# A change to a kernel

A Trainium2 kernel in raw Bass. Each change is traced through the code before it is run; then its result is given, and at the end why.

## The inputs

From the reference program:

~~~python
D_MODEL = 2048
BATCH = 1
SEQ = 256
DEPTH = 1
N_MIXERS = 3
EPS = 1e-6
SB_HEADS = 16
SB_HEAD_DIM = D_MODEL // SB_HEADS
SB_WIDTH = SB_HEADS * SB_HEAD_DIM
Q_BLOCK = 128
GM_CHUNK = 128
GM_GROUPS = 16
GM_WIDTH = D_MODEL
GM_GROUP_DIM = GM_WIDTH // GM_GROUPS
SSD_INNER = 2 * D_MODEL
SSD_HEAD_DIM = 64
SSD_HEADS = SSD_INNER // SSD_HEAD_DIM
SSD_GROUPS = 8
SSD_HPG = SSD_HEADS // SSD_GROUPS
SSD_STATE = 128
SSD_CONV = 4
SSD_CHUNK = 128
SSD_CONV_DIM = SSD_INNER + 2 * SSD_GROUPS * SSD_STATE
SSD_PROJ = SSD_INNER + SSD_CONV_DIM + SSD_HEADS
MLP_HIDDEN = 4 * D_MODEL
N_A = len(range(0, DEPTH, N_MIXERS))
N_B = len(range(1, DEPTH, N_MIXERS))
N_C = len(range(2, DEPTH, N_MIXERS))
DEPTH_2 = 2
MIX = D_MODEL
D_MLA = MIX // 2
D_CONV = MIX - D_MLA
N_HEADS = 8
NOPE_DIM = 128
ROPE_DIM = 64
V_DIM = D_MLA // N_HEADS
QK_DIM = NOPE_DIM + ROPE_DIM
Q_LORA = 512
KV_LORA = 256
ROPE_THETA = 10000.0
CONV_K = 31
_drawn_inputs = setup_inputs
def setup_inputs(seed=0):
    out = dict(first_inputs(seed))
    for name, value in second_inputs(seed + 1).items():
        if name != "x":
            out[name + "_2"] = value
    return out
def setup_inputs(seed=0):
    import zlib
    import numpy as np
    out = dict(_drawn_inputs(seed))
    spreads = {}
    factors = {'norm_mix_g': 3.837,
     'norm_mlp_g': 3.291,
     'sb_q_norm_g': 8.0,
     'sb_k_norm_g': 8.0,
     'ada_b_2': 4.893,
     'norm_g_2': 3.779,
     'q_lat_g_2': 8.0,
     'kv_lat_g_2': 8.0,
     'q_norm_g_2': 8.0,
     'k_norm_g_2': 8.0,
     'glu_b_2': 8.0,
     'dw_b_2': 8.0,
     'conv_ln_g_2': 5.456,
     'conv_ln_b_2': 8.0,
     'b_pw_2': 8.0}
    for name, (base, spread) in spreads.items():
        noise = np.random.default_rng([zlib.crc32(name.encode()), seed]).standard_normal(out[name].shape)
        drawn = base * np.exp(spread * noise) if base else spread * noise
        out[name] = __import__('jax').numpy.asarray(drawn.astype(out[name].dtype))
    for name, factor in factors.items():
        out[name] = (out[name] * factor).astype(out[name].dtype)
    return out
~~~

## The kernel

This version passes the check below. Parts that the changes do not touch are left out, as marked.

~~~python
import numpy as np
import concourse.bass as bass
from concourse import mybir
from collections import defaultdict
from contextlib import ExitStack
F32 = mybir.dt.float32
F32R = mybir.dt.float32r
I32 = mybir.dt.int32
ALU = mybir.AluOpType
ACT = mybir.ActivationFunctionType
AXX = mybir.AxisListType.X
K = 1024
EPS = 1e-6
D = 2048
NR, NH, LA = 5, 4, 3
class Tally:
    def __init__(self, sem, step=1):
        self.sem, self.step, self.n, self.value = sem, step, 0, {}
    def up(self, *name):
        self.n += self.step
        self.value[name] = self.n
        return self.sem, self.step
    def at(self, *name):
        return self.sem, self.value.get(name, 1)
class Banks:
    def __init__(self, P, first, ready, emptied):
        self.P, self.first, self.sem_ready, self.sem_emptied = P, first, ready, emptied
# ... lines 28 to 32 left out
    def ap(self, name):
        return self.P[:, self.first + self.use.get(name, 0) % 4, :]
    def filled(self, name):
        return self.sem_ready[self.use.get(name, 0) % 4], 1
    def ready(self, name):
        n = self.use.get(name, 0)
        return self.sem_ready[n % 4], n // 4 + 1
    def drained(self, name):
        return self.sem_emptied[self.use.get(name, 0) % 4], 1
    def emptied(self, name):
        n = self.use.get(name, 0)
        return self.sem_emptied[n % 4], n // 4 + 1
class Nothing:
    def wait_ge(self, *a, **k):
        return self
# ... lines 48 to 52 left out
        self.first, self.last, self.pair, self.n = first, last, pair, n
        self.halves = g[0] == "z" and c < 4
def build(nc, A, out):
    ctx = ExitStack()
    with ctx:
        sem = lambda n: ctx.enter_context(nc.semaphore(n))
        at = [16512]
        def put(name, shape, dt=F32, off=None):
            size = int(np.prod(shape[1:])) * 4
            if off is None:
                off = at[0]
                at[0] += (size + 31) // 32 * 32
            return nc.alloc_sbuf_tensor_at(name, shape, dt, offset=off)
# ... lines 66 to 69 left out
        oA = at[0]
# ... lines 71 to 76 left out
        FB = put("FB", [128, 4, 512])
        oPB = at[0]
        U0 = put("U0", [128, 2, 512])
        CST = put("CST", [128, 6 * 128 + 32 + 1])
        VC = put("VC", [128, 276])
        DW = put("DW", [128, 2, 8, 31])
        MOD = put("MOD", [128, 2, 48])
# ... lines 84 to 93 left out
        IDN = CST[:, 0:128]
# ... lines 95 to 98 left out
        ONE = CST[:, 640:768]
# ... lines 100 to 120 left out
        SCG = put("SCG", [128, 2, 1024], off=o2 + 8 * K)
        KLH = put("KLH", [128, 2, 256], F32R, off=o2 + 16 * K)
        KLL = put("KLL", [128, 2, 256], F32R, off=o2 + 18 * K)
        KV = put("KV", [128, 2, 512], off=o2 + 20 * K)
        QN = put("QN", [128, 2, 384], off=o2 + 24 * K)
        QR = put("QR", [128, 4, 64], off=o2 + 27 * K)
        KR2 = put("KR2", [128, 4, 64], off=o2 + 28 * K)
        TT = put("TTr", [128, 4, 512], off=o2 + 29 * K)
        SCO = put("SCO", [128, 2, 384], off=o2 + 37 * K)
        PTB = put("PTB", [128, 2, 384], off=o2 + 40 * K)
        KR = put("KR", [128, 2, 64], off=o2 + 43 * K)
        RK = put("RK", [128, 2, 64], off=o2 + 43 * K + 512)
        ULH = put("ULH", [128, 8, 256], F32R, off=oA)
# ... lines 134 to 140 stand in the diff
        NK = put("NK", [128, 2, 256], off=oBL + 4 * K)
        QLH = put("QLH", [128, 4, 256], F32R, off=oBL + 8 * K)
# ... lines 143 to 148 stand in the diff
                 ("q_norm_g_2", 2), ("k_norm_g_2", 2)],
                [("dw_b_2", 16), ("glu_b_2", 32), ("c_2", 16)], [("ada_b_2", 96)]]
        nrow, at_col = [16, 0, 0], [0, 114, 178]
        for g, names in enumerate(rows):
            for name, n in names:
                r = nrow[g]
                src = A[name][:, 0:128] if name in ("q_norm_g_2", "k_norm_g_2") else A[name].rearrange("a (r p) -> (a r) p", p=128)
# ... lines 156 to 158 left out
        late.append((DR[:, :, :], A["dw_w_2"].rearrange("l k c -> k l c"), {}))
        late.append((PI[:, :], A["positions_2"].rearrange("a (t p) -> p (a t)", p=128), {"allow_slow_non_contiguous": True}))
# ... lines 161 to 163 left out
        of = lambda name, n, l: col[name][:, n * l:n * l + n]
        units, done, after, pairs_used, side = [], {}, defaultdict(list), [0, 0], [0]
        opened = {}
        def unit(g, c, src, r0, k0, nk, c0, w, first, last, pair=None):
# ... lines 168 to 223 left out
        L0, zend = [], []
        for l in range(2):
# ... lines 226 to 298 left out
            for i in range(248):
                after[b + 9 + i * 89 // 248].append(("conv", l, i))
# ... lines 301 to 304 left out
            after[s + 2].append(("ln_centre", l))
            after[s + 4].append(("ln_var", l))
            after[s + 5].append(("ln_rstd", l))
            after[s + 6].append(("ln_scale", l))
# ... lines 309 to 317 stand in the diff
        items, step_of, split = [], {}, defaultdict(list)
        for u in range(NU):
            step = u - 2 if u < 3 else max(u - 4, 0)
            items.append(("w", u))
            split[step].append(len(items) - 1)
            while adas and u >= 16 and 192 - len(adas) < 192 * (u - 15) / (first_end - 48):
                nxt = u + 1
                items.append(("a", adas.pop(0)))
# ... lines 326 to 331 stand in the diff
            transfers[i % NR] += 2 if kind == "w" and units[n].halves else 1
            landed.append(16 * transfers[i % NR])
        ada_of = lambda l, pc, kt: 96 * l + 16 * pc + kt
# ... lines 335 to 343 left out
        raw = [sem(f"raw{i}") for i in range(NR)]
        ada_used, w_high, w_low, unit_done = sem("ada_used"), sem("w_high"), sem("w_low"), sem("unit_done")
        pair_emptied = [sem("pair_emptied0"), sem("pair_emptied1")]
# ... lines 347 to 352 stand in the diff
        sq_sum, ms, rstd = tally("square_sums"), tally("mean_square"), tally("rstd")
        x_high, h_high, h_low, n_act, n_dve, scl = tally("x_high"), tally("h_high"), tally("h_low"), tally("norm_act"), tally("norm_dve"), tally("mod_scale")
        qk_sq, qk_ms, qk_done, qk_red = tally("qk_squares"), tally("qk_mean"), tally("qk_normed"), tally("qk_reduced")
        lnexp, tn_mask, a_exp, a_mask, bh_high = tally("sb_log"), tally("sb_neg"), tally("sb_exp"), tally("sb_att"), tally("att_high")
        hid_sq, hid_high, hid_low = tally("hid_square"), tally("hid_high"), tally("hid_low")
        pads, tabs, sig = tally("pads"), tally("tables"), tally("sigmoid")
        lat_sq, lat_ms, lat_r, lat_high = tally("lat_squares"), tally("lat_mean"), tally("lat_rstd"), tally("lat_high")
        kr_sq, kr_ms, kr_rot = tally("krope_squares"), tally("krope_mean"), tally("krope_rotated")
        q_sq, q_ms, q_rstd, q_rot, rot = tally("q_squares"), tally("q_mean"), tally("q_rstd"), tally("q_rotated"), tally("rotating")
# ... lines 362 to 373 stand in the diff
            return pair_emptied[p], n + 1
        def psum(g, c, t, w=512):
            return P[:, 2 * opened[g, c][0] + t, 0:w]
# ... lines 377 to 388 left out
        def tensor_program(e):
            def bank(name):
                n = T.take(name)
                if n >= 4:
                    e.wait_ge(T.sem_emptied[n % 4], n // 4)
                return T.ap(name)
# ... lines 395 to 398 left out
            def x_turn(g, i):
# ... lines 400 to 402 left out
                turn(pb, X, 1, 2 * i + 1).then_inc(*T.filled(("x_turn", g, i)))
            def columns():
# ... lines 405 to 410 left out
                m.then_inc(*T.filled(("columns", 0)))
            def taps():
# ... lines 413 to 418 left out
                m.then_inc(*T.filled(("columns", 1)))
            def ada_sum(l, pc):
                pb = bank(("ada", l, pc))
                e.wait_ge(ada_used, ada_of(l, pc, 15) + 1)
# ... lines 423 to 425 left out
                m.then_inc(*T.filled(("ada", l, pc)))
            def qk_turn(j, kind):
                e.wait_ge(*qk_done.at(j, kind))
                for hp in range(2):
# ... lines 430 to 432 left out
                    m.then_inc(*T.filled(("qk", j, kind, hp)))
            def sb_scores(j, hp):
                for kind in range(2):
                    e.wait_ge(*T.emptied(("qk", j, kind, hp)))
                for h in (2 * hp, 2 * hp + 1):
# ... lines 438 to 440 left out
                    m.then_inc(*T.filled(("z", j, h)))
# ... lines 442 to 467 left out
            def h_turn(l, n):
# ... lines 469 to 472 left out
                turn(pb, N, 1, 2 * n + 1).then_inc(*T.filled(("h", l, n)))
            def glu(l, ct):
# ... lines 475 to 478 left out
                turn(pb, U, 1, 2 + ct % 2).then_inc(*T.filled(("glu", l, ct)))
            def lat_turn(l, c, i):
# ... lines 481 to 484 left out
                turn(pb, src, 1, 2 * i + 1).then_inc(*T.filled(("lat", l, c, i)))
            def att_turn(l, g, which):
                pb = bank(("tt", l, g, which))
                e.wait_ge(*(emptied(("q", l), g), emptied(("k", l), g), q_rot.at(l, g), k_rope.at(l, g))[which])
# ... lines 489 to 493 left out
                m.then_inc(*T.filled(("tt", l, g, which)))
            def att_scores(l, g, h):
# ... lines 496 to 498 left out
                e.wait_ge(*rope_zero.at(0))
# ... lines 500 to 503 left out
                m.then_inc(*T.filled(("sc", l, g, h)))
            def att_flip(l, g, h):
                pb = bank(("pt", l, g, h))
                e.wait_ge(*ex.at(l, g, h))
                for i in range(3):
                    m = e.transpose(pb[:, i * 128:(i + 1) * 128], SCO[:, h, i * 128:(i + 1) * 128], IDN)
                m.then_inc(*T.filled(("pt", l, g, h)))
            def att_out(l, g):
# ... lines 512 to 519 left out
                m.then_inc(*T.filled(("ao", l, g)))
            def att_back(l, g):
# ... lines 522 to 525 left out
                turn(pb, src, 1, 1).then_inc(*T.filled(("ab", l, g)))
            def ln_mean(l):
# ... lines 528 to 531 left out
                m.then_inc(*T.filled(("lnm", l)))
            def ln_var(l):
                pb = bank(("lnv", l))
                for part in range(2):
                    e.wait_ge(*ln_d.at(l, "squares", part))
                    for t in range(2):
                        m = e.matmul(pb[:, t:t + 1], FB[:, 3, part * 256 + t * 128:part * 256 + (t + 1) * 128], ONE[:, 0:1],
                                     start=part == 0 and t == 0, stop=part == 1 and t == 1, skip_group_check=True)
                m.then_inc(*T.filled(("lnv", l)))
            def ln_scale(l):
                pb = bank(("lnr", l))
                e.wait_ge(*ln_p.at(l))
# ... lines 544 to 567 stand in the diff
                elif g == "wo":
                    e.wait_ge(*T.emptied(("av", k // 4, k // 2 % 2)))
                elif g[0] == "m2":
                    e.wait_ge(*hid_low.at(2 * g[1] + k // 4, k // 2 % 2))
# ... lines 572 to 582 left out
            for i in range(4):
                e.matmul(P[:, 3, 0:256], FB[:, 0, 0:128], FB[:, 0, 0:256], start=True, stop=True)
            e.wait_ge(s_gain, 16)
            e.wait_ge(s_idn, 16)
            pb = bank(("mix", 0))
            e.transpose(pb[:, 0:16], VR[0:16, 0, :], CST[0:16, 0:16]).then_inc(*T.filled(("mix", 0)))
            for name, *a in after[-2] + after[-1]:
                if name in tasks:
                    tasks[name](*a)
            for n, u in enumerate(units):
                H, L = low_of[u.g]
# ... lines 594 to 604 stand in the diff
                s = n % NH
                for k in range(u.nk):
                    wh, wl = WH[:, s, k * u.w:(k + 1) * u.w], WL[:, s, k * u.w:(k + 1) * u.w]
                    for t in range(2):
                        o = P[:, 2 * u.pair + t, 0:u.w]
                        xh, xl = H[:, u.k0 + k, t * 128:(t + 1) * 128], L[:, u.k0 + k, t * 128:(t + 1) * 128]
                        e.matmul(o, xh, wh, start=st and k == 0, stop=False)
                        e.matmul(o, xh, wl, start=False, stop=False)
                        m = e.matmul(o, xl, wh, start=False, stop=u.last and k == u.nk - 1)
                m.then_inc(unit_done, 1)
# ... lines 615 to 617 left out
        def scalar_program(e):
            def wait_chunk(g, c):
                e.wait_ge(unit_done, done[g, c] + 1)
            scratch_free = []
            def square_sum(scratch, x, total, tally, *name, scale=1.0):
                if scratch_free:
                    e.wait_ge(*scratch_free.pop())
                e.activation(scratch, x, ACT.Square, scale=scale, accum_out=total).then_inc(*tally.up(*name))
                scratch_free.append(tally.at(*name))
            def x_turn(g, i):
                gain = VC[:, 0:16] if g == "qkv" else col["norm_mlp_g"]
                e.wait_ge(*(T.emptied(("mix", 0)) if g == "qkv" else cols.at("rest")))
                if g == "m1":
                    e.wait_ge(unit_done, done["qkv", 11] + 1)
# ... lines 632 to 655 left out
            def qk_evict(j, kind):
# ... lines 657 to 663 left out
                m.then_inc(pair_emptied[opened["qkv", 3 * j + kind][0]], 1)
            def v_evict(j):
# ... lines 666 to 670 left out
                m.then_inc(pair_emptied[opened["qkv", 3 * j + 2][0]], 1)
# ... lines 672 to 735 left out
            def z_evict(l, c):
                g = ("z", l)
                wait_chunk(g, c)
                drained = (pair_emptied[opened[g, c][0]], 1)
# ... lines 740 to 761 left out
                else:
# ... lines 763 to 765 left out
                    e.activation(dst[:, 1, o:o + 512], psum(g, c, 1), f).then_inc(*drained)
# ... lines 767 to 780 left out
            def q_evict(l, g):
# ... lines 782 to 786 left out
                e.activation(QN[:, 1, :], psum(("q", l), g, 1, 384), ACT.Copy, scale=ST[:, 11:12]).then_inc(pair_emptied[opened[("q", l), g][0]], 1)
# ... lines 788 to 803 left out
            def k_scale(l, g):
                e.wait_ge(*k_nrm.at(l, g))
# ... lines 806 to 809 left out
                m.then_inc(pair_emptied[opened[("k", l), g][0]], 1)
            def att_turn(l, g, which):
# ... lines 812 to 815 left out
                if which == 0:
                    e.activation(TT[:, 0, :], T.ap(name), ACT.Copy, scale=GQ[:, 1 + l:2 + l]).then_inc(*T.drained(name))
                else:
                    e.activation(TT[0:n, which, :], T.ap(name)[0:n, :], ACT.Copy).then_inc(*T.drained(name))
            def att_scores(l, g, h):
                m, r = ST[:, 44 + 2 * h:46 + 2 * h], ST[:, 28 + h:31 + h]
                e.wait_ge(*mx.at(l, g, h))
                e.activation(SCO[:, h, 0:128], SCO[:, h, 0:128], ACT.Exp, scale=r[:, 0:1], bias=m[:, 0:1], accum_out=ST[:, 48 + 2 * h:49 + 2 * h])
                e.activation(SCO[:, h, 128:384], SCO[:, h, 128:384], ACT.Exp, scale=r[:, 2:3], bias=m[:, 1:2],
                             accum_out=ST[:, 49 + 2 * h:50 + 2 * h]).then_inc(*ex.up(l, g, h))
            def att_flip(l, g, h):
# ... lines 827 to 829 left out
                e.activation(PTB[:, h, :], T.ap(("pt", l, g, h))[:, 0:384], ACT.Copy).then_inc(*T.drained(("pt", l, g, h)))
            def att_back(l, g):
                e.wait_ge(*T.ready(("ab", l, g)))
                e.activation(flat(BH[:, 2 * g:2 * g + 2, :]), T.ap(("ab", l, g)), ACT.Copy).then_inc(*o_high.up(l, g))
            def ln_centre(l):
# ... lines 835 to 843 stand in the diff
                for i in range(2):
                    ct = 2 * cp + i
                    m = e.activation(SQL[:, cp, i * 256:(i + 1) * 256], CA[:, ct, :], ACT.Silu, scale=lg[:, ct:ct + 1], bias=lb[:, ct:ct + 1])
                m.then_inc(*ul_high.up(l, cp, "silu"))
                e.wait_ge(unit_done, zend[l])
                e.wait_ge(*ul_high.at(l, cp, "silu"))
                e.activation(flat(ULH[:, 2 * cp:2 * cp + 2, :]), SQL[:, cp, :], ACT.Copy).then_inc(*ul_high.up(l, cp))
            def gate_act(l):
# ... lines 852 to 860 stand in the diff
                e.activation(flat(BH[:, kt:kt + 2, :]), T.ap(("pt2", l, c, i)), ACT.Copy).then_inc(*p_high.up(l, c, i))
# ... lines 862 to 869 stand in the diff
                    if kind == "w":
                        size = units[n].nk * units[n].w
                        e.wait_ge(raw[i % NR], landed[i])
                        if n >= NH:
                            e.wait_ge(unit_done, n - NH + 1)
                        e.activation(WH[:, n % NH, 0:size], RAW[:, i % NR, 0:size], ACT.Copy).then_inc(w_high, 1)
            e.dma_start(CST[:, 0:128], A["consts"][:, 0:128]).then_inc(s_idn, 16)
            e.dma_start(VR[0:16, 0, :], A["norm_mix_g"].rearrange("a (r p) -> (a r) p", p=128)).then_inc(s_gain, 16)
            e.dma_start(CST[:, 128:801], A["consts"][:, 128:801]).then_inc(s_cst, 16)
# ... lines 879 to 884 left out
        def vector_program(e):
# ... lines 886 to 889 left out
            def scaled_low(L, H, pb, gain, kt, name):
                for k in range(2):
                    m = fma(L[:, kt + k, :], pb[:, k * 256:(k + 1) * 256], gain[:, kt + k:kt + k + 1], H[:, kt + k, :].bitcast(F32), ALU.mult, ALU.subtract)
                m.then_inc(*T.drained(name))
# ... lines 894 to 898 left out
            def x_add(g, c):
                e.wait_ge(unit_done, done[g, c] + 1)
# ... lines 901 to 903 left out
                m.then_inc(pair_emptied[opened[g, c][0]], 1)
            def rms(g):
                for c in range(4):
                    e.wait_ge(*sq_sum.at(g, c, 1))
                e.tensor_reduce(ST[:, 72:74], ST[:, 64:72].rearrange("p (a b) -> p a b", b=4), AXX, ALU.add).then_inc(*ms.up(g, "sum"))
                e.wait_ge(*ms.at(g, "sum"))
                e.tensor_scalar(ST[:, 72:74], ST[:, 72:74], 1.0 / D, EPS, ALU.mult, ALU.add).then_inc(*ms.up(g))
            def columns():
# ... lines 912 to 915 left out
                e.tensor_copy(VC[:, 178:274], pb[:, 256:352]).then_inc(*T.drained(("columns", 0)))
                e.wait_ge(*T.emptied(("columns", 0)))
                e.tensor_scalar(GQ[:, 0:1], col["sb_q_norm_g"], 128.0 ** -0.5, None, ALU.mult).then_inc(*cols.up("rest"))
                e.tensor_tensor(GQ[:, 1:3], col["q_norm_g_2"], col["k_norm_g_2"], ALU.mult).then_inc(*cols.up("gq"))
            def taps():
                e.wait_ge(*T.ready(("columns", 1)))
                e.wait_ge(s_cst, 16)
                e.tensor_copy(DW[:, :, :, :].rearrange("p a b c -> p (a b c)"), T.ap(("columns", 1))[:, 0:496]).then_inc(*T.drained(("columns", 1)))
# ... lines 924 to 929 left out
                chain(e.tensor_scalar(kk, kk, 12582912.0, None, ALU.add), "up")
# ... lines 931 to 943 left out
            def ada_sum(l, pc):
                name, o = ("ada", l, pc), 8 * pc
                e.wait_ge(*T.ready(name))
                e.tensor_tensor(MOD[:, l, o:o + 8], T.ap(name)[:, 0:8], col["ada_b_2"][:, 48 * l + o:48 * l + o + 8], ALU.add).then_inc(*T.drained(name))
            def qk_norm(j, kind):
                o = 8 + 24 * kind
                e.wait_ge(*qk_sq.at(j, kind))
                e.tensor_reduce(ST[:, o:o + 8], SQ[:, :].rearrange("p (a d) -> p a d", d=128), AXX, ALU.add).then_inc(*qk_red.up(j, kind))
                e.wait_ge(*qk_red.at(j, kind))
                e.tensor_scalar(ST[:, o + 8:o + 16], ST[:, o:o + 8], 1.0 / 128, EPS, ALU.mult, ALU.add).then_inc(*qk_ms.up(j, kind))
            def sb_scores(j, hp):
                for h in (2 * hp, 2 * hp + 1):
# ... lines 956 to 960 left out
                    fma(TN[:, h, :], z, 0.0, TL[:, h, :], ALU.max, ALU.add).then_inc(*T.drained(("z", j, h)))
            def sb_sums(j, hp):
                for h in (2 * hp, 2 * hp + 1):
                    e.wait_ge(*T.ready(("sum", j, h)))
                    e.wait_ge(*T.emptied(("z", j, h)))
                    e.tensor_tensor(TA[:, h, :], T.ap(("sum", j, h))[:, 0:384], TA[:, h, :], ALU.add).then_inc(*T.drained(("sum", j, h)))
            def sb_out(j, hp):
                kt = 4 * j + 2 * hp
                e.wait_ge(*bh_high.at(j, hp))
                low(flat(BL[:, kt:kt + 2, :]), T.ap(("av", j, hp)), flat(BH[:, kt:kt + 2, :])).then_inc(*T.drained(("av", j, hp)))
            def hid_turn(c, i):
                kt = 8 * (c // 2 % 2) + 4 * (c % 2) + 2 * i
                e.wait_ge(*hid_high.at(c, i))
                low(flat(BL[:, kt:kt + 2, :]), FB[:, (2 * c + i) % 2, :], flat(BH[:, kt:kt + 2, :])).then_inc(*hid_low.up(c, i))
            def mod_scale(l):
                for pc in (2, 3):
                    e.wait_ge(*T.emptied(("ada", l, pc)))
                e.wait_ge(unit_done, L0[l])
                fma(SCL[:, :], MOD[:, l, 16:32], 1.0, of("norm_g_2", 16, l), ALU.add, ALU.mult).then_inc(*scl.up(l))
            def x_norm(l, j):
                if j == 0:
                    e.wait_ge(*rstd.at(("m2", 7) if l == 0 else ("o", 0)))
                    e.wait_ge(*scl.at(l))
                e.tensor_scalar(N[:, 0, j * 512:(j + 1) * 512], X[:, 0, j * 512:(j + 1) * 512], ST[:, 74:75], None, ALU.mult).then_inc(*n_dve.up(l, j))
            def h_turn(l, n):
                name = ("h", l, n)
                if n % 2 == 0:
# ... lines 988 to 990 left out
                    for i in range(2):
                        kt = 2 * n + i
                        m = e.tensor_scalar(FB[:, n % 4, i * 256:(i + 1) * 256], T.ap(name)[:, i * 256:(i + 1) * 256],
                                            SCL[:, kt:kt + 1], MOD[:, l, kt:kt + 1], ALU.mult, ALU.add)
                    m.then_inc(*T.drained(name))
            def h_low_(l, n):
                e.wait_ge(*h_high.at(l, n))
                low(flat(AL[:, 2 * n:2 * n + 2, :]), FB[:, n % 4, :], flat(AH[:, 2 * n:2 * n + 2, :])).then_inc(*h_low.up(l, n))
            def pads_(l):
                e.wait_ge(*T.ready(("h", l, 7)))
                e.memset(UT[:, :, 0:30], 0.0).then_inc(*pads.up(l))
                if l == 0:
                    e.memset(TT[64:128, 2:4, :], 0.0).then_inc(*rope_zero.up(0))
            def rope_tables(l):
                e.wait_ge(*angle_a.at("cos"))
                e.wait_ge(s_late, 16 * len(late))
                if l:
                    e.wait_ge(*rot.at(l - 1, 3, 1))
# ... lines 1009 to 1012 left out
            def rotate(o, x, tab, n, name, turned):
# ... lines 1014 to 1018 left out
                e.tensor_tensor(tm[0], x2, tb[1], ALU.mult).then_inc(*rot.up(*name, 0))
                e.tensor_tensor(o2_, x2, tb[2], ALU.mult)
                e.tensor_tensor(tm[1], x1, tb[3], ALU.mult).then_inc(*rot.up(*name, 1))
                e.wait_ge(*rot.at(*name, 0))
                e.tensor_tensor(o1, o1, tm[0], ALU.subtract)
                e.wait_ge(*rot.at(*name, 1))
                e.tensor_tensor(o2_, o2_, tm[1], ALU.add).then_inc(*turned)
            def glu(l, ct):
# ... lines 1027 to 1031 left out
                fma(UT[:, ct, 30:286], T.ap(("glu", l, ct))[:, 0:256], bg[:, ct:ct + 1], FB[:, 2, o:o + 256], ALU.add, ALU.mult).then_inc(*T.drained(("glu", l, ct)))
            def z_evict(l, c):
                if c in (4, 5):
                    o, n = (6, 512) if c == 4 else (14, 256)
                    e.wait_ge(*lat_sq.at(l, c, 1))
                    e.tensor_scalar(ST[:, o + 2:o + 4], ST[:, o:o + 2], 1.0 / n, EPS, ALU.mult, ALU.add).then_inc(*lat_ms.up(l, c))
                if c == 5:
                    e.wait_ge(*kr_sq.at(l, 1))
                    e.tensor_scalar(ST[:, 58:60], ST[:, 56:58], 1.0 / 192, EPS, ALU.mult, ALU.add).then_inc(*kr_ms.up(l))
# ... lines 1041 to 1047 left out
            def q_rope(l, g):
                e.wait_ge(*q_sq.at(l, g, 3))
                e.tensor_scalar(ST[:, 24:28], ST[:, 20:24], 192.0 * EPS, None, ALU.add).then_inc(*q_ms.up(l, g))
# ... lines 1051 to 1054 left out
            def k_rstd(l, g):
                e.wait_ge(*k_sq.at(l, g, 3))
# ... lines 1057 to 1060 left out
            def k_scale(l, g):
# ... lines 1062 to 1067 left out
                e.tensor_tensor(KR2[:, :, :].rearrange("p (t h) d -> p t h d", t=2),
                                RK[:, :, :].rearrange("p t (h d) -> p t h d", h=1).to_broadcast([128, 2, 2, 64]),
                                ST[:, 40:44].rearrange("p (t h d) -> p t h d", t=2, d=1).to_broadcast([128, 2, 2, 64]), ALU.mult).then_inc(*k_rope.up(l, g))
            def att_scores(l, g, h):
# ... lines 1072 to 1078 left out
                e.tensor_copy(SCO[:, h, 128:256], pb[:, 128:256]).then_inc(*T.drained(name))
                e.wait_ge(*T.emptied(name))
                e.tensor_reduce(m[:, 0:1], SCO[:, h, 0:128], AXX, ALU.max)
                e.tensor_reduce(m[:, 1:2], SCO[:, h, 128:384], AXX, ALU.max).then_inc(*mx.up(l, g, h, "max"))
                e.wait_ge(*mx.at(l, g, h, "max"))
                e.wait_ge(*q_rstd.at(l, g))
                fma(m, m, -1.0, ST[:, 28 + h:31 + h:2], ALU.mult, ALU.mult).then_inc(*mx.up(l, g, h))
            def att_recip(l, g):
                for h in range(2):
                    e.wait_ge(*ex.at(l, g, h))
                e.reciprocal(ST[:, 52:56], ST[:, 48:52]).then_inc(*rcp.up(l, g))
            def att_out(l, g):
                pb, f = T.ap(("ao", l, g)), FB[:, g % 2, :]
                e.wait_ge(*T.ready(("ao", l, g)))
                e.wait_ge(*rcp.at(l, g))
# ... lines 1094 to 1100 left out
                m.then_inc(*T.drained(("ao", l, g)))
            def att_back(l, g):
                e.wait_ge(*o_high.at(l, g))
                low(flat(BL[:, 2 * g:2 * g + 2, :]), T.ap(("ab", l, g)), flat(BH[:, 2 * g:2 * g + 2, :])).then_inc(*T.drained(("ab", l, g)))
            def conv(l, i):
                ct, k = 2 * (i // 62) + i % 2, i % 62 // 2
                x, w = UT[:, ct, k:k + 256], DW[:, l, ct, k:k + 1]
                if k == 0:
                    e.wait_ge(*T.emptied(("glu", l, ct)))
                    e.wait_ge(*T.emptied(("columns", 1)))
                    e.tensor_scalar(CA[:, ct, :], x, w, of("dw_b_2", 8, l)[:, ct:ct + 1], ALU.mult, ALU.add).then_inc(*conv_d.up(l, ct, 0))
                else:
                    e.wait_ge(*conv_d.at(l, ct, k - 1))
                    fma(CA[:, ct, :], x, w, CA[:, ct, :], ALU.mult, ALU.add).then_inc(*conv_d.up(l, ct, k))
            def over_tiles(o, x):
                return e.tensor_reduce(o, x.rearrange("p c n -> p n c"), AXX, ALU.add)
            def ln_sum(l, part):
                for ct in range(4 * part, 4 * part + 4):
                    e.wait_ge(*conv_d.at(l, ct, 30))
                over_tiles(FB[:, 2, part * 256:(part + 1) * 256], CA[:, 4 * part:4 * part + 4, :]).then_inc(*ln_d.up(l, "sum", part))
            def ln_centre(l):
                e.wait_ge(*T.ready(("lnm", l)))
                mean = T.ap(("lnm", l))[:, 0:256].rearrange("p (a n) -> p a n", a=1).to_broadcast([128, 4, 256])
                for i in range(2):
                    ca = CA[:, 4 * i:4 * i + 4, :]
                    fma(ca, mean, -1.0 / 1024, ca, ALU.mult, ALU.add).then_inc(*(T.drained(("lnm", l)) if i else ln_d.up(l, "centred")))
                for i in range(2):
                    e.wait_ge(*ln_a.at(l, 2 * i + 1))
                    sq = SQL[:, 2 * i:2 * i + 2, :].rearrange("p a (c n) -> p (a c) n", c=2)
                    over_tiles(FB[:, 3, i * 256:(i + 1) * 256], sq).then_inc(*ln_d.up(l, "squares", i))
            def ln_rstd(l):
                e.wait_ge(*T.ready(("lnv", l)))
                e.tensor_scalar(ST[:, 76:78], T.ap(("lnv", l))[:, 0:2], 1.0 / 1024, EPS, ALU.mult, ALU.add).then_inc(*T.drained(("lnv", l)))
            def ln_scale(l):
                e.wait_ge(*T.ready(("lnr", l)))
                rstd = T.ap(("lnr", l))[:, 0:256].rearrange("p (a n) -> p a n", a=1).to_broadcast([128, 4, 256])
                for i in range(2):
                    ca = CA[:, 4 * i:4 * i + 4, :]
                    e.tensor_tensor(ca, ca, rstd, ALU.mult).then_inc(*(T.drained(("lnr", l)) if i else ln_d.up(l, "normed")))
            def ln_act(l, cp):
                e.wait_ge(*ul_high.at(l, cp))
                low(flat(ULL[:, 2 * cp:2 * cp + 2, :]), SQL[:, cp, :], flat(ULH[:, 2 * cp:2 * cp + 2, :])).then_inc(*ul_low.up(l, cp))
            def p_evict(l, c):
                e.wait_ge(unit_done, done[("p", l), c] + 1)
# ... lines 1145 to 1153 stand in the diff
                low(flat(BL[:, kt:kt + 2, :]), T.ap(("pt2", l, c, i)), flat(BH[:, kt:kt + 2, :])).then_inc(*T.drained(("pt2", l, c, i)))
# ... lines 1155 to 1161 stand in the diff
                    e.wait_ge(*x_mid.at(l, c - 1, 1))
                for t in range(2):
                    m = e.tensor_tensor(FB[:, t, :], psum(g, c, t), G[:, c * 512:(c + 1) * 512], ALU.mult)
                m.then_inc(pair_emptied[opened[g, c][0]], 1)
                e.wait_ge(*emptied(g, c))
                for t in range(2):
                    o = X[:, t, c * 512:(c + 1) * 512]
                    e.tensor_tensor(o, o, FB[:, t, :], ALU.add).then_inc(*(x_done if part else x_mid).up(l, c, t))
            tasks = dict(x_turn=x_turn, x_add=x_add, rms=rms, columns=columns, taps=taps, ada_sum=ada_sum, qk_norm=qk_norm, sb_scores=sb_scores, sb_sums=sb_sums,
                         sb_out=sb_out, hid_turn=hid_turn, mod_scale=mod_scale, x_norm=x_norm, h_turn=h_turn, h_low=h_low_, pads=pads_, rope_tables=rope_tables,
                         glu=glu, z_evict=z_evict, lat_turn=lat_turn, q_rope=q_rope, k_rstd=k_rstd, k_scale=k_scale,
                         att_scores=att_scores, att_recip=att_recip, att_out=att_out, att_back=att_back, conv=conv, ln_sum=ln_sum, ln_centre=ln_centre,
                         ln_rstd=ln_rstd, ln_scale=ln_scale, ln_act=ln_act, p_evict=p_evict, p_turn=p_turn, o_add=o_add)
            def lows(step):
                for i in split[step]:
# ... lines 1177 to 1182 left out
                    else:
                        l, pc, kt = n
                        acc = ACC2[:, (6 * l + pc) % 2, :]
                        e.wait_ge(raw[i % NR], landed[i])
                        if kt == 0:
                            e.wait_ge(*c_act.at(0))
                            q = 6 * l + pc - 2
                            if q >= 0:
                                e.wait_ge(*T.ready(("ada", q // 6, q % 6)))
                            e.tensor_scalar(acc, r, CC[:, 0:1], None, ALU.mult).then_inc(ada_used, 1)
                        else:
                            e.wait_ge(ada_used, ada_of(l, pc, kt))
                            fma(acc, r, CC[:, kt:kt + 1], acc, ALU.mult, ALU.add).then_inc(ada_used, 1)
            e.memset(FB[:, 0, 0:256], 0.0).then_inc(warm, 1)
            e.wait_ge(*T.ready(("mix", 0)))
            e.tensor_copy(VC[:, 0:16], T.ap(("mix", 0))[:, 0:16]).then_inc(*T.drained(("mix", 0)))
# ... lines 1199 to 1203 left out
        def pool_program(e):
# ... lines 1205 to 1211 left out
            def qk_evict(j, kind):
# ... lines 1213 to 1216 left out
                e.tensor_tensor(SQ[:, :], nat, nat, ALU.mult).then_inc(*qk_sq.up(j, kind))
            def qk_norm(j, kind):
# ... lines 1219 to 1223 left out
                e.tensor_tensor(n8, n8, spread(ST[:, o + 16:o + 24], 8, 128), ALU.mult).then_inc(*qk_done.up(j, kind))
# ... lines 1225 to 1240 left out
            def q_rope(l, g):
                e.wait_ge(*q_ms.at(l, g))
                power(ST[:, 28:32], ST[:, 24:28], 4).then_inc(*q_rstd.up(l, g))
            def k_rstd(l, g):
                e.wait_ge(*k_ms.at(l, g))
                power(ST[:, 40:44], ST[:, 36:40], 4).then_inc(*k_rs.up(l, g))
# ... lines 1247 to 1251 left out
            e.wait_ge(s_cst, 16)
            for step in range(-2, NU):
                for name, *a in after[step]:
                    if name in tasks:
# ... lines 1256 to 1261 stand in the diff
                    before, m = items[i - NR]
                    if before == "w":
                        e.wait_ge(w_low, m + 1)
                    else:
# ... lines 1266 to 1277 left out
                else:
                    l, pc, kt = n
                    dst, src = RAW[:, i % NR, :], A["ada_w_2"][l, kt * 128:(kt + 1) * 128, pc * 1024:(pc + 1) * 1024]
                e.dma_start(dst, src).then_inc(raw[i % NR], 16)
            for c in range(4):
                e.dma_start(X[:, :, c * 512:(c + 1) * 512], x_in[:, :, c * 512:(c + 1) * 512]).then_inc(s_x[c], 16)
                load(c)
# ... lines 1285 to 1290 stand in the diff
                elif i < 12 + len(late):
                    dst, src, k = late[i - 12]
                    e.dma_start(dst, src, **k).then_inc(s_late, 16)
            for c in range(4):
# ... lines 1295 to 1302 left out
        T.n = 0
# ... lines 1304 to 1350 left out
~~~

## The check

Each version is built for the chip and then run in the instruction-level simulator with its race detector on. The run must end, and the outputs must be finite and agree with the reference within bounds. A version can fail by a data race, a semaphore race, a deadlock, NaN or inf, wrong values, a read of memory that it has not written, or a refusal by the build. The simulator fills memory that was never written with NaN and refuses most reads of bytes that still belong to an earlier tile. The race detector takes semaphore waits and drains, with what follows from them, as order. Queue order serves between TensorE's matmuls and transposes, except in the row-tile case below; on another engine it does not order a compute instruction's write after an earlier compute instruction's read, whatever the distance. It also counts as data races, when nothing orders them, two engines on one PSUM bank and 32-partition quadrant, reads included; two matmuls from different row tiles of one tiling mode into one bank and quadrant; and two Pool instructions in which different Q7 cores both read or both write the same 16 partitions, the cores being counted from each operand's start partition. A wait on an engine's compute instruction covers its earlier compute instructions. Most reads of SBUF or PSUM bytes last written under another tensor's name are refused, padding included.

## Change 1, to the kernel above

~~~diff
--- before.py
+++ after.py
@@ -134,7 +134,7 @@
         ULL = put("ULL", [128, 8, 256], F32R, off=oA + 8 * K)
         G = put("G", [128, D], off=oA + 16 * K)
         MP = put("MP", [128, 2, 512], off=oA + 24 * K)
-        BR = put("BR", [1, 1024], off=oA + 28 * K)
+        BR = put("BR", [128, 1024], off=oA + 28 * K)
         U1 = put("U1", [128, 2, 512], off=oBH + 4 * K)
         CA = put("CA", [128, 8, 256], off=oBH + 8 * K)
         NQ = put("NQ", [128, 2, 512], off=oBL)
@@ -143,6 +143,7 @@
         QLL = put("QLL", [128, 4, 256], F32R, off=oBL + 12 * K)
         RT = put("RT", [128, 256], off=oBL + 6 * K + 512)
         P = ctx.enter_context(nc.psum_tensor("P", [128, 8, 512], F32))
+        gates = nc.dram_tensor("gates", (2, D), F32).ap()
         vload, late, col = [], [], {"norm_mix_g": VC[:, 0:16]}
         rows = [[("norm_mlp_g", 16), ("norm_g_2", 32), ("q_lat_g_2", 8), ("kv_lat_g_2", 4),
                  ("conv_ln_g_2", 16), ("conv_ln_b_2", 16), ("sb_q_norm_g", 1), ("sb_k_norm_g", 1),
@@ -309,9 +310,6 @@
             for cp in range(4):
                 after[s + 6 + cp].append(("ln_act", l, cp))
             s = zend[l] - 1
-            after[s].append(("pw_bias", l))
-            for j in range(4):
-                after[s + j].append(("gate_rows", l, j))
             after[s + 9].append(("gate_act", l))
         NU = len(units)
         adas = [(l, pc, kt) for l in range(2) for pc in range(6) for kt in range(16)]
@@ -326,6 +324,8 @@
                 split[nxt - 4].append(len(items) - 1)
                 if items[-1][1][2] == 15:
                     after[nxt - 1].append(("ada_sum", items[-1][1][0], items[-1][1][1]))
+                    if items[-1][1][1] == 5:
+                        after[nxt].append(("gate_row", items[-1][1][0]))
         assert not adas
         landed, transfers = [], [0] * NR
         for i, (kind, n) in enumerate(items):
@@ -347,6 +347,7 @@
         T = Banks(P, 4, [sem(f"bank_ready{i}") for i in range(4)], [sem(f"bank_emptied{i}") for i in range(4)])
         s_idn, s_late, warm = sem("identity_in"), sem("late_vectors_in"), sem("warm_operand")
         s_cst, s_gain, s_vec, s_bias, s_out = sem("consts_in"), sem("gain_in"), sem("vectors_in"), sem("bias_in"), sem("stored")
+        s_row, s_gate = [sem("gate_row0"), sem("gate_row1")], sem("gate_in")
         s_x = [sem(f"x_in{c}") for c in range(4)]
         tally = lambda n: Tally(sem(n))
         cols, c_act, angle_d, angle_a = tally("columns"), tally("c_act"), tally("angle_vec"), tally("angle_sin")
@@ -362,12 +363,12 @@
         k_sq, k_ms, k_rs, k_nrm, k_rope = tally("k_squares"), tally("k_mean"), tally("k_rstd"), tally("k_scale"), tally("k_rope")
         rope_zero = tally("rope_rows_cleared")
         mx, ex, rcp, o_high = tally("score_max"), tally("score_exp"), tally("score_recip"), tally("o_high")
-        conv_d, x_mid = tally("conv"), tally("x_half_added")
+        conv_d, x_mid, p_bias, p_gated = tally("conv"), tally("x_half_added"), tally("p_biased"), tally("p_gated")
         ln_d, ln_a, ln_p, ul_high, ul_low, gact = tally("ln_dve"), tally("ln_square"), tally("ln_rstd"), tally("ul_high"), tally("ul_low"), tally("gate_silu")
         p_high, x_done = tally("p_high"), tally("x_added")
         tallies = [cols, c_act, angle_d, angle_a, sq_sum, ms, rstd, x_high, h_high, h_low, n_act, n_dve, scl, qk_sq, qk_ms, qk_done, qk_red,
                    lnexp, tn_mask, a_exp, a_mask, bh_high, hid_sq, hid_high, hid_low, pads, tabs, sig, lat_sq, lat_ms, lat_r, lat_high,
-                   kr_sq, kr_ms, kr_rot, q_sq, q_ms, q_rstd, q_rot, rot, k_sq, k_ms, k_rs, k_nrm, k_rope, rope_zero, mx, ex, rcp, o_high, conv_d, x_mid,
+                   kr_sq, kr_ms, kr_rot, q_sq, q_ms, q_rstd, q_rot, rot, k_sq, k_ms, k_rs, k_nrm, k_rope, rope_zero, mx, ex, rcp, o_high, conv_d, x_mid, p_bias, p_gated,
                    ln_d, ln_a, ln_p, ul_high, ul_low, gact, p_high, x_done]
         def emptied(g, c):
             p, n = opened[g, c]
@@ -544,24 +545,20 @@
                 for t in range(2):
                     m = e.matmul(pb[:, t * 128:(t + 1) * 128], ST[:, 78 + t:79 + t].to_broadcast([128, 128]), IDN, start=True, stop=True)
                 m.then_inc(*T.filled(("lnr", l)))
-            def gate_rows(l, j):
-                pb = bank(("gate", l, j))
-                if j == 0:
-                    for pc in (4, 5):
-                        e.wait_ge(*T.emptied(("ada", l, pc)))
-                for i in range(4):
-                    gc = MOD[:, l, 32 + 4 * j + i:33 + 4 * j + i].to_broadcast([128, 128])
-                    m = e.matmul(pb[:, i * 128:(i + 1) * 128], gc, IDN, start=True, stop=True)
-                m.then_inc(*T.filled(("gate", l, j)))
+            def gate_row(l):
+                pb = bank(("gate", l))
+                for pc in (4, 5):
+                    e.wait_ge(*T.emptied(("ada", l, pc)))
+                e.transpose(pb[0:16, 0:128], MOD[:, l, 32:48], IDN).then_inc(*T.filled(("gate", l)))
             def p_turn(l, c, i):
                 pb = bank(("pt2", l, c, i))
-                e.wait_ge(*emptied(("p", l), c))
+                e.wait_ge(*p_gated.at(l, c))
                 turn(pb, MP, 0, 2 * i)
                 turn(pb, MP, 1, 2 * i + 1).then_inc(*T.filled(("pt2", l, c, i)))
             tasks = dict(x_turn=x_turn, columns=columns, taps=taps, ada_sum=ada_sum, qk_turn=qk_turn, sb_scores=sb_scores, sb_sums=sb_sums, sb_out=sb_out,
                          hid_turn=hid_turn, h_turn=h_turn, glu=glu, lat_turn=lat_turn, att_turn=att_turn, att_scores=att_scores,
                          att_flip=att_flip, att_out=att_out, att_back=att_back, ln_mean=ln_mean, ln_var=ln_var, ln_scale=ln_scale,
-                         gate_rows=gate_rows, p_turn=p_turn)
+                         gate_row=gate_row, p_turn=p_turn)
             def await_rows(g, k):
                 if g in ("qkv", "m1"):
                     e.wait_ge(*T.emptied(("x_turn", g, k // 2)))
@@ -594,11 +591,6 @@
                 st = u.first
                 if st and u.n:
                     e.wait_ge(pair_emptied[u.pair], u.n)
-                if st and u.g[0] == "p":
-                    e.wait_ge(s_bias, 16 * (u.g[1] + 1))
-                    for t in range(2):
-                        e.matmul(P[:, 2 * u.pair + t, 0:u.w], ONE[0:1, :], BR[0:1, u.c * 512:(u.c + 1) * 512], start=True, stop=False)
-                    st = False
                 if u.c == 0:
                     await_rows(u.g, u.k0)
                 e.wait_ge(w_low, n + 1)
@@ -835,9 +827,6 @@
                 for cp in range(4):
                     e.wait_ge(*(ln_d.at(l, "centred") if cp < 2 else T.emptied(("lnm", l))))
                     e.activation(SQL[:, cp, :], flat(CA[:, 2 * cp:2 * cp + 2, :]), ACT.Square).then_inc(*ln_a.up(l, cp))
-            def pw_bias(l):
-                e.wait_ge(unit_done, zend[l])
-                e.dma_start(BR[0:1, :], A["b_pw_2"][l:l + 1, :]).then_inc(s_bias, 16)
             def ln_act(l, cp):
                 lg, lb = of("conv_ln_g_2", 8, l), of("conv_ln_b_2", 8, l)
                 e.wait_ge(*(ln_d.at(l, "normed") if cp < 2 else T.emptied(("lnr", l))))
@@ -852,9 +841,12 @@
                 e.wait_ge(*emptied(("z", l), 9))
                 g = SCG[:, :, :].rearrange("p t n -> p (t n)")
                 e.activation(g, g, ACT.Silu).then_inc(*gact.up(l))
-            def gate_rows(l, j):
-                e.wait_ge(*T.ready(("gate", l, j)))
-                e.activation(G[:, j * 512:(j + 1) * 512], T.ap(("gate", l, j)), ACT.Copy).then_inc(*T.drained(("gate", l, j)))
+            def gate_row(l):
+                row = FB[0:16, 2, l * 128:(l + 1) * 128]
+                e.wait_ge(*T.ready(("gate", l)))
+                e.activation(row, T.ap(("gate", l))[0:16, 0:128], ACT.Copy).then_inc(*T.drained(("gate", l)))
+                e.wait_ge(*T.emptied(("gate", l)))
+                e.dma_start(gates[l, :].rearrange("(r p) -> r p", p=128), row).then_inc(s_row[l], 16)
             def p_turn(l, c, i):
                 kt = 8 + 4 * c + 2 * i
                 e.wait_ge(*T.ready(("pt2", l, c, i)))
@@ -862,8 +854,8 @@
             tasks = dict(x_turn=x_turn, x_square=x_square, columns=columns, angles=angles, qk_evict=qk_evict, v_evict=v_evict, qk_turn=qk_turn,
                          sb_scores=sb_scores, sb_sums=sb_sums, sb_out=sb_out, hid_evict=hid_evict, hid_turn=hid_turn, x_norm=x_norm, h_turn=h_turn,
                          z_evict=z_evict, glu=glu, lat_turn=lat_turn, q_evict=q_evict, k_evict=k_evict, k_scale=k_scale, att_turn=att_turn, att_scores=att_scores,
-                         att_flip=att_flip, att_back=att_back, ln_centre=ln_centre, pw_bias=pw_bias, ln_act=ln_act, gate_act=gate_act,
-                         gate_rows=gate_rows, p_turn=p_turn)
+                         att_flip=att_flip, att_back=att_back, ln_centre=ln_centre, ln_act=ln_act, gate_act=gate_act,
+                         gate_row=gate_row, p_turn=p_turn)
             def highs(step):
                 for i in split[step]:
                     kind, n = items[i]
@@ -1145,9 +1137,13 @@
                 e.wait_ge(*gact.at(l))
                 if c:
                     e.wait_ge(*T.ready(("pt2", l, 0, 1)))
-                for t in range(2):
-                    m = e.tensor_tensor(MP[:, t, :], psum(("p", l), c, t), SCG[:, t, c * 512:(c + 1) * 512], ALU.mult)
-                m.then_inc(pair_emptied[opened[("p", l), c][0]], 1)
+                e.wait_ge(s_bias, 16 * (l + 1))
+                e.tensor_tensor(MP[:, 0, :], psum(("p", l), c, 0), BR[:, c * 512:(c + 1) * 512], ALU.add).then_inc(*p_bias.up(l, c))
+                e.tensor_tensor(MP[:, 1, :], psum(("p", l), c, 1), BR[:, c * 512:(c + 1) * 512], ALU.add).then_inc(pair_emptied[opened[("p", l), c][0]], 1)
+                e.wait_ge(*p_bias.at(l, c))
+                e.tensor_tensor(MP[:, 0, :], MP[:, 0, :], SCG[:, 0, c * 512:(c + 1) * 512], ALU.mult)
+                e.wait_ge(*emptied(("p", l), c))
+                e.tensor_tensor(MP[:, 1, :], MP[:, 1, :], SCG[:, 1, c * 512:(c + 1) * 512], ALU.mult).then_inc(*p_gated.up(l, c))
             def p_turn(l, c, i):
                 kt = 8 + 4 * c + 2 * i
                 e.wait_ge(*p_high.at(l, c, i))
@@ -1155,7 +1151,7 @@
             def o_add(l, part, c):
                 g = (("oa", "ob")[part], l)
                 e.wait_ge(unit_done, done[g, c] + 1)
-                e.wait_ge(*T.emptied(("gate", l, c)))
+                e.wait_ge(s_gate, 16 * (l + 1))
                 if part:
                     e.wait_ge(*(x_mid.at(l, 3, 1) if c == 0 else x_done.at(l, c - 1, 1)))
                 elif c:
@@ -1256,6 +1252,11 @@
                         tasks[name](*a)
         def sync_program(e):
             x_in = A["x"][0].rearrange("(t p) d -> p t d", p=128)
+            def rows(l):
+                e.wait_ge(s_row[l], 16)
+                e.wait_ge(unit_done, zend[l])
+                e.dma_start(G[:, :], gates[l:l + 1, :].to_broadcast([128, D])).then_inc(s_gate, 16)
+                e.dma_start(BR[:, :], A["b_pw_2"][l:l + 1, :].to_broadcast([128, 1024])).then_inc(s_bias, 16)
             def load(i):
                 kind, n = items[i]
                 if i >= NR:
@@ -1285,6 +1286,9 @@
             load(4)
             for i in range(5, len(items)):
                 load(i)
+                for l in range(2):
+                    if items[i] == ("w", zend[l] + 8):
+                        rows(l)
                 if i < 12:
                     for dst, src, k in vload[2 * i - 10:2 * i - 8]:
                         e.dma_start(dst, src, **k).then_inc(s_vec, 16)
~~~

### Trace

1. Hunks in order.
- BR grows from [1,1024] to [128,1024] at oA+28K.
- A DRAM tensor `gates` (2, 2048) is added.
- `pw_bias` and four `gate_rows` per layer leave the schedule.
- `gate_row(l)` is scheduled at `after[nxt]`, one step after the ada_sum with pc 5.
- Semaphores `s_row[0..1]` and `s_gate` and tallies `p_bias` and `p_gated` are added.
- Tensor: `gate_row` transposes MOD[:, l, 32:48] into 16 rows of one bank. `p_turn` waits on `p_gated`. The bias matmul and its `s_bias` wait go.
- Scalar: `gate_row` copies the bank to FB[0:16, 2, l*128:(l+1)*128] and stores that to `gates[l]` by DMA.
- Vector: `p_evict` adds BR and then multiplies by SCG. `o_add` waits on `s_gate`.
- Sync: `rows(l)` after the load of unit zend[l]+8 fills G and BR by broadcast DMA.

2. BR space. 1024 fp32 is 4 KiB, so BR ends at oA+32K. A [1,1024] tile already reserves 4 KiB on every partition, and `put` with `off` does not move `at[0]`. The offsets ULH 0, ULL 8K, G 16K, MP 24K, BR 28K do not overlap. There is no growth.

3. Gate values. MOD column 32+r at partition p goes to row r, column p. The DMA writes `gates[l, :]` viewed as `(r p) -> r p`, so element 128r+p is MOD[p, l, 32+r]. The old code filled G columns 128·(4j+i) from MOD column 32+4j+i, which is the same mapping. The transpose has a [128,16] input, a 128×128 identity and a 16×128 output, within one bank. ScalarE may read PSUM; the DMA touches only SBUF and DRAM.

4. Is MOD complete? PE waits `T.emptied(("ada", l, pc))` for pc 4 and 5. Vector increments those after writing MOD. The pc 5 ada_sum is at step nxt-1 and gate_row at step nxt, so each queue meets them in that order. This closes.

5. DRAM write then read. Scalar stores with `then_inc(s_row[l], 16)`, and sync issues the G load only after `e.wait_ge(s_row[l], 16)`. Each layer has its own semaphore and row. The Trainium skill's DMA page says the full 16 is what shows that the data landed; that wait is present. The scalar DMA itself waits `T.emptied(("gate", l))`, which the Copy increments, so the row is written before it is read.

6. G and BR over older bytes. They lie 16K to 32K past oA, the region used before as operands of the z units. `rows` waits `unit_done` ≥ zend[l], the same wait the removed `pw_bias` had. For l=1 the old readers of G are the o_adds of layer 0. Their results feed X, the norm, the h turns and the z matmuls of layer 1, which zend[1] covers. `s_gate` and `s_bias` reach 16 for layer 0 and 32 for layer 1, and the second increments follow the layer-0 waits by the same chain.

7. Could sync deadlock? At `("w", zend[l] + 8)` the loads through zend+8 have been issued. Units below zend need only earlier loads. The gate DMA depends on ada items completed in the first block. So `rows` can finish, after which p_evict and o_add find 16·(l+1).

8. p_evict. MP[:,0] add increments p_bias; MP[:,1] add increments pair_emptied. The multiply of half 0 waits p_bias, and that of half 1 waits `emptied(("p", l), c)`. The last multiply increments p_gated, which covers the earlier one, and `p_turn` waits on it. For c=1, `T.ready(("pt2", l, 0, 1))` protects MP from PE reads still in flight. Each add has one PSUM input and one SBUF input. The first p matmul now has `start=st and k == 0` with st true, so the accumulation opens properly. This closes.

9. When does gate_row run, and who else uses FB[:, 2]? The 192 ada items are spread from u=16 by `192 - len(adas) < 192 * (u - 15) / (first_end - 48)`. The layer-0 pc 5 kt 15 item is number 96, half way; the layer-1 one is number 192, near u = first_end-33. Both gate_rows therefore fall in the first block, before the h turns of layer 0. Earlier scratch use in that block by left-out lines cannot be judged.

10. The next printed writer is vector `h_turn(0, 2)`: n is even, n % 4 = 2, and for i=0 it writes `FB[:, n % 4, i * 256:(i + 1) * 256]`, that is FB[:, 2, 0:256] on all partitions. The rows of both gate DMAs, columns 0:128 and 128:256 on partitions 0 to 15, lie inside it. Is this write ordered after the DMAs' reads?

11. The DMA read ends with `s_row[l]`, a semaphore this change creates, so no left-out unchanged line can wait on it. Its only wait is in sync's `rows(l)`. For l=0 that call follows the load of unit zend[0]+8, and that load comes behind w_low of an item about five back. The z units below zend[0] consume the h turns' results, so h_turn(0, 2) has run before `rows(0)` completes. `rows(1)` is later still. The `T.drained(("gate", l))` increment belongs to the Copy, which precedes the DMA, so the bank's release says nothing about the read. Scalar's later instructions do not help: issuing a DMA is not its completion, and the DMA page gives only the completion semaphore as an order.

12. So on every schedule the read of FB[0:16, 2, 0:128] by the gate_row(0) DMA and the write by h_turn(0, 2) are unordered. The same holds for gate_row(1) with columns 128:256. In time they are far apart, many units, so values would probably be right, but distance is not order for a detector that follows waits.

13. Remaining places: `o_add` loses the `T.emptied(gate)` waits, but `s_gate` covers the writer of G. Tensor loses its `s_bias` wait, and vector has it before reading BR. Both are sound.

14. Ranking: the unordered DMA read of FB slot 2 against h_turn's overwrite is certain from printed lines and comes before any layer-0 use of G or BR. No wrong-value or deadlock path was found. The forecast is a data race reported in SBUF on FB.

Verdict before the run: it fails with a data race (chance of passing: 13 in 100).

### Result

The version failed with a data race.

~~~text
RaceCondition: Single-core race (core 0)
WRITE(FB_57) without proper synchronization with prior op READ(FB_57) that updates gate_row0 to 16, but this WRITE only waited on gate_row0 >= 0. The prior op is SDMA packets on HWDGE queue of Activation (qActDynamicHW) engines 0,1,2,3,4,5,6,7,8,9,10,11,12,13,14,15 (#3 on engine 0).
Prior Instruction I-2907 : ACT DMACopy wait:S[bank_emptied1]>=23 out=[dt.float32@gates_set:[[128, 16], [1, 128]]] in=[dt.float32@FB_57_set+1024:[[2048, 16], [1, 128]]] queue=qActDynamicHW mode=Copy oob_is_err=True cce_op=AluOpType.bypass single_packet=False ant_dge_precooked=True  update:S[gate_row0]+=16
Current Instruction I-7158 : DVE TensorScalarPtr wait:S[bank_ready3]>=31 out=[dt.float32@FB_57_set+1024:[[2048, 128], [1, 256]]] in=[dt.float32@P_set+3584:[[4096, 128], [1, 256]], dt.float32@SCL_69_set+4:[[16, 128], [1, 1]], dt.float32@MOD_62_set+4:[[96, 128], [1, 1]]] op0=AluOpType.mult reverse0=False op1=AluOpType.add reverse1=False apply_transpose=False is_tensor_scalar_addr=False is_scalar_tensor_tensor=False is_tensor_tensor_scan=False negate_second_output=False 
~~~

## Trying a fix

Steps 10 to 12 found it. The message pairs I-2907, the ACT copy reading `FB_57_set+1024` and updating `gate_row0`, with DVE I-7158, whose `SCL_69_set+4` gives kt = 4, hence `h_turn(0, 2)`. The vector queue must wait for both `s_row` semaphores there, since that write also covers gate_row1's columns.

~~~diff
--- before.py
+++ after.py
@@ -981,4 +981,7 @@
                     if n > 3:
                         e.wait_ge(*h_low.at(l, n - 4))
+                    if (l, n) == (0, 2):
+                        e.wait_ge(s_row[0], 16)
+                        e.wait_ge(s_row[1], 16)
                     for i in range(2):
                         kt = 2 * n + i
~~~

Both DMAs' full counts now precede the first write of `h_turn(0, 2)`, and later vector writes of FB slot 2 follow it. Both `gate_row` tasks lie in the first block, so their DMAs need nothing from the layer-0 h turns and the waits should not deadlock. No space changes. The remaining risk is a later fault in the G or BR loads, or in a left-out use of slot 2, that the first report hid. Chance of passing: 84 in 100.

The patched version passed the check.

The pass confirms that waits on `s_row[0]` and `s_row[1]` before `h_turn(0, 2)` close the race; the patched version was not run on a chip. They cure the fault and keep the DRAM path. No run tested the `s_row[1]` wait alone. Vector may now stall there until both stores have landed. The forecast's placing of both `gate_row` tasks rests on the left-out `first_end`.

## Why change 1 failed

The deciding rule is the Trainium skill's DMA page: only the full completion increment shows that a DMA has finished, so a wait on that count orders the next writer of its source, and `h_turn(0, 2)` followed no such wait. Before the change no gate row passed through FB: the Copy went from PSUM straight into G, and `o_add` waited for the bank's release before it read G, so no DMA read of FB was left for `h_turn(0, 2)` to follow.

On a chip nothing ordered the two either. The store was issued long before, so an actual overwrite is unlikely; not run.

The trace in hindsight. Steps 10 to 12 decided it, naming the slot, the writer and the missing wait. Step 9 placed both rows before the layer-0 h turns through `first_end`, whose definition is left out. The message bears this out for row 0. For row 1 the pass does: vector now waits for that store at `h_turn(0, 2)`, and the run ended. Step 6 took the earlier users of the G and BR region from left-out lines, and it traced old readers for G but not for BR. The patched version keeps those accesses and adds only waits, which supports the closings of steps 5 to 8 in the simulator.

To carry over. When a change stores from a shared scratch slot by DMA, find the next compute-engine instruction that writes the stored bytes and check that it is ordered, directly or through a chain, behind a wait that shows the store complete, such as one on its own completion semaphore, and not merely behind the copy that filled the slot.
